# A change to a kernel

A Trainium2 kernel in Tile for eight cores. Each change is traced through the code before it is run; then its result is given, and at the end why.

## The inputs

From the reference program:

~~~python
D_MODEL = 1024
BATCH = 1
SEQ = 1024
DEPTH = 1
CTX_LEN = 256
GRID_W = 64
POOL_WIDTH = D_MODEL
POOL_GROUPS = 4
POOL_GROUP_DIM = POOL_WIDTH // POOL_GROUPS
POOL_WINDOWS = (2, 4, 8, 16)
N_HEADS = 16
QK_NOPE = 128
QK_ROPE = 64
V_DIM = 128
Q_LORA = 256
KV_LORA = 128
MLA_WIDTH = N_HEADS * V_DIM
ROPE_THETA = 10000.0
Q_BLOCK = 128
NORM_EPS = 1e-6
IN_SPLITS = (POOL_WIDTH, POOL_WIDTH, Q_LORA, KV_LORA + QK_ROPE, MLA_WIDTH, D_MODEL, D_MODEL)
IN_WIDTH = sum(IN_SPLITS)
kernel_name = "hybrid_pool_mla_prefix_dit_block"
_drawn_inputs = setup_float32
def setup_float32(seed: int = 0) -> dict:
    key = jax.random.key(0)
    ks = jax.random.split(key, 20)
    f32 = jnp.float32
    n = lambda k, shape, s: jax.random.normal(k, shape, f32) * s
    return {
        "x": n(ks[0], (BATCH, SEQ, D_MODEL), 1.0),
        "c": n(ks[1], (BATCH, D_MODEL), 1.0),
        "ctx": n(ks[2], (BATCH, CTX_LEN, D_MODEL), 1.0),
        "c_ctx": n(ks[3], (D_MODEL,), 1.0),
        "ada_w": n(ks[4], (DEPTH, D_MODEL, 3 * D_MODEL), D_MODEL ** -0.5),
        "ada_b": n(ks[5], (DEPTH, 3 * D_MODEL), 0.02),
        "norm_g": 1.0 + n(ks[6], (DEPTH, D_MODEL), 0.05),
        "w_in": n(ks[7], (DEPTH, D_MODEL, IN_WIDTH), D_MODEL ** -0.5),
        "b_gate": n(ks[8], (DEPTH, 2 * D_MODEL), 0.02),
        "w_pool": n(ks[9], (DEPTH, POOL_GROUPS, POOL_GROUP_DIM, POOL_GROUP_DIM), POOL_GROUP_DIM ** -0.5),
        "pool_scale": 1.0 + n(ks[10], (DEPTH, POOL_WIDTH), 0.1),
        "q_norm_g": 1.0 + n(ks[11], (DEPTH, Q_LORA), 0.05),
        "w_qb": n(ks[12], (DEPTH, Q_LORA, N_HEADS * (QK_NOPE + QK_ROPE)), Q_LORA ** -0.5),
        "kv_norm_g": 1.0 + n(ks[13], (DEPTH, KV_LORA), 0.05),
        "w_kvb": n(ks[14], (DEPTH, KV_LORA, N_HEADS * (QK_NOPE + V_DIM)), KV_LORA ** -0.5),
        "w_proj_pool": n(ks[15], (DEPTH, POOL_WIDTH, D_MODEL), POOL_WIDTH ** -0.5),
        "w_proj_mla": n(ks[16], (DEPTH, MLA_WIDTH, D_MODEL), MLA_WIDTH ** -0.5),
        "w_out": n(ks[17], (DEPTH, D_MODEL, D_MODEL), D_MODEL ** -0.5),
        "final_g": 1.0 + n(ks[18], (D_MODEL,), 0.05),
    }
def setup_float32(seed=0):
    import zlib
    import numpy as np
    out = dict(_drawn_inputs(seed))
    spreads = {}
    factors = {'ctx': 8.0,
     'ada_b': 4.093,
     'norm_g': 2.679,
     'b_gate': 8.0,
     'q_norm_g': 8.0,
     'kv_norm_g': 8.0}
    for name, (base, spread) in spreads.items():
        noise = np.random.default_rng([zlib.crc32(name.encode()), seed]).standard_normal(out[name].shape)
        drawn = base * np.exp(spread * noise) if base else spread * noise
        out[name] = __import__('jax').numpy.asarray(drawn.astype(out[name].dtype))
    for name, factor in factors.items():
        out[name] = (out[name] * factor).astype(out[name].dtype)
    return out
def setup_inputs():
    return {k: jnp.asarray(v).astype(jnp.bfloat16) for k, v in setup_float32(0).items()}
~~~

## The kernel

This version passes the check below. Parts that the changes do not touch are left out, as marked.

~~~python
import contextlib
import numpy as np
from concourse import mybir
import concourse.bass as bass
from concourse.libnrt import PhysicalAddress
from concourse.masks import make_identity
from concourse.replica_groups import get_dma_mask_from_physical, logical_to_physical_core_id
F32 = mybir.dt.float32
BF = mybir.dt.bfloat16
F16 = mybir.dt.float16
AF = mybir.ActivationFunctionType
ALU = mybir.AluOpType
AX = mybir.AxisListType
GROUPS = [list(range(8))]
SYNC = (mybir.DependencyClass.Sync, mybir.DependencyReason.DATA)
def input_shard_spec():
    cores = ("core_a", "core_b", "hbm")
    return {
        "ctx": (None, cores, None),
        "ada_w": (None, None, cores),
        "ada_b": (None, cores),
    }
def _tables():
    grid_w, half = 64, 32
    t_row = np.repeat(np.arange(16, dtype=np.float32), grid_w)
    t_col = np.tile(np.arange(grid_w, dtype=np.float32), 16)
# ... lines 27 to 32 left out
    kt = np.concatenate([cos, sin * sgn], axis=1).astype(np.float32)
# ... lines 34 to 55 left out
def kernel(tc, ins, outs):
    with contextlib.ExitStack() as es:
        E = mybir.EngineType
        es.enter_context(tc.manual_schedule(engines={E.PE, E.DVE, E.Activation, E.SP, E.Pool}))
        _body(tc, ins, outs, es)
def _body(tc, ins, outs, es):
# ... lines 62 to 64 left out
    w_in = ins["w_in"][0].rearrange("(k p) c -> p k c", p=128)
# ... lines 66 to 73 left out
    def s_tile(shape, dt, name):
        return ps0.tile(shape, dt, name=name, tag="s")
    vec = sb.tile([16, 128], BF, name="vec")
    vec1 = sb.tile([11, 128], BF, name="vec1")
    vec2 = sb.tile([11, 128], BF, name="vec2")
    def rows(ap):
        return ap.rearrange("(k p) -> k p", p=128)
    nc.sync.dma_start(out=vec[0:8, :], in_=rows(ins["c"][0]))
    nc.scalar.dma_start(out=vec[8:16, :], in_=rows(ins["c_ctx"]))
    ada = wp.tile([128, 8, 384], BF, name="ada", tag="wch")
# ... lines 84 to 86 left out
    xh = sb.tile([48, 1024], BF, name="xh")
    nc.scalar.dma_start(out=xh[0:32, :], in_=ins["ctx"][0])
    pid = nc.sync.partition_id()
    xo = sb.tile([128, 1024], BF, name="xo")
# ... lines 91 to 94 left out
    wqkv = wp.tile([128, 8, 448], BF, name="wqkv", tag="wch")
    nc.sync.dma_start(out=wqkv[:, 0:4, :], in_=w_in[:, 0:4, 2048:2496])
    ones_b = sb.tile([128, 512], BF, name="ones_b")
    nc.vector.memset(ones_b[:], 1.0)
    def po_alloc(shape, dt, name):
        return psr.tile(shape, dt, name=name, tag="po")
    def sm_alloc(shape, dt, name):
        return psr.tile(shape, dt, name=name, tag="sm")
    def dummies(n, w=512):
        pdm = psr.tile([128, 512], F32, name="pdm", tag="f")
        for _ in range(n):
            nc.tensor.matmul(pdm[:, 0:w], lhsT=ones_b[:, 0:128], rhs=ones_b[:, 0:w], start=True, stop=True, skip_group_check=True)
    dummies(4)
    idb = sb.tile([128, 128], BF, name="idb")
    make_identity(nc, idb[:])
    mhalf = sb.tile([128, 4], F32, name="mhalf")
    nc.gpsimd.memset(mhalf[:], -0.5)
    warm = sb.tile([128, 1], F32, name="warm")
# ... lines 113 to 115 left out
    idh = sb.tile([128, 128], F16, name="idh")
    nc.vector.tensor_copy(idh[:], idb[:])
    st = sb.tile([128, 8], F32, name="st")
    nc.vector.memset(st[:], 1.0)
    s3 = sb.tile([128, 4], F32, name="s3")
    nc.vector.memset(s3[:], 1.0)
    ones_h = sb.tile([128, 128], F16, name="ones_h")
# ... lines 123 to 126 left out
    qrp = sb.tile([128, 16, 128], F16, name="qrp")
    cka = sb.tile([128, 10, 129], F16, name="cka")
    nc.gpsimd.memset(qrp[:], 0.0)
    nc.gpsimd.memset(cka[:, :, 128:129], 1.0)
    def rsqrt(dst, src, eps=1e-6):
        nc.gpsimd.tensor_scalar(src, src, eps, None, ALU.add)
        nc.gpsimd.tensor_tensor(dst, src, mhalf[:, 0:1], ALU.pow)
    pv = s_tile([128, 16], BF, "pv")
    nc.tensor.transpose(pv[:], vec[:], idb[0:16, 0:16])
    vc = sb.tile([128, 16], F32, name="vc")
    nc.vector.tensor_copy(vc[:], pv[:])
    th = sb.tile([128, 16], F32, name="th")
    nc.scalar.activation(th[:], vc[:], AF.Tanh, scale=0.5)
    nc.vector.tensor_scalar(th[:], th[:], 0.5, 0.5, ALU.mult, ALU.add)
    sc = sb.tile([128, 2, 8], F16, name="sc")
# ... lines 142 to 145 left out
    vc1 = sb.tile([128, 11], F32, name="vc1")
# ... lines 147 to 154 left out
    adm = sb.tile([128, 3, 2], F32, name="adm")
    adm_i = nc.vector.tensor_tensor(adm[:], pa[:], vc1[:, 8:11].unsqueeze(2).to_broadcast([128, 3, 2]), ALU.add)
    pv2 = s_tile([128, 11], BF, "pv2")
    nc.tensor.transpose(pv2[:], vec2[:], idb[0:11, 0:11])
    vc2 = sb.tile([128, 11], F32, name="vc2")
    ps_half = sb.tile([128, 8], F32, name="ps_half")
    junk = sb.tile([128, 1024], BF, name="junk")
    junk2 = sb.tile([48, 1024], BF, name="junk2")
    nc.scalar.activation(junk[:], xo[:], AF.Square, scale=1.0 / 32, accum_out=st[:, 0:1])
    adg = sb.tile([128, 8, 6], F32, name="adg")
# ... lines 165 to 172 left out
    dgx = sb.tile([128, 128], F16, name="dgx")
    nc.vector.tensor_scalar(dgx[:], idh[:], st[:, 2:3], None, ALU.mult)
    dgh = sb.tile([48, 48], F16, name="dgh")
    nc.vector.tensor_scalar(dgh[:], idh[0:48, 0:48], st[0:48, 3:4], None, ALU.mult)
    nc.vector.tensor_copy(vc2[:], pv2[:])
    nc.vector.tensor_scalar(ps_half[:], vc2[:, 3:11], 0.5, None, ALU.mult)
    pxo = []
    for ks in ((0, 1, 2), (3, 4, 5, 6), (7,)):
        t = s_tile([128, len(ks), 128], F32, "pxo") if len(ks) > 1 else psr.tile([128, 1, 128], F32, name="pxo7", tag="sm")
        for n, k in enumerate(ks):
            nc.tensor.matmul(t[:, n, :], lhsT=xo[:, k * 128:(k + 1) * 128], rhs=dgx[:], start=True, stop=True)
            pxo.append(t[:, n, :])
    pxh = s_tile([128, 8, 48], F32, "pxh")
    for k in range(8):
        nc.tensor.matmul(pxh[:, k, :], lhsT=xh[:, k * 128:(k + 1) * 128], rhs=dgh[:], start=True, stop=True)
    def held(dma, src):
        tc.add_manual_dep(dma.ins, src.ins.name, mybir.DependencyInfo(*SYNC), reason="exchange goes first")
    held(nc.sync.dma_start(out=wqkv[:, 4:8, :], in_=w_in[:, 4:8, 2048:2496]), adm_i)
    tab = sb.tile([128, 1040], F16, name="tab")
    nc.sync.dma_start(out=tab[:], in_=d_tab[bass.ds(pid, 1)].rearrange("r p t -> (r p) t"))
    wqbt, wkvt = [], []
    for g in range(4):
        t = sb.tile([128, 2, 768], BF, name=f"wqb{g}")
        wqbt.append(t)
        t = sb.tile([128, 1024], BF, name=f"wkv{g}")
        wkvt.append(t)
    def load_g(g):
        d1 = nc.sync.dma_start(out=wqbt[g][:], in_=w_qb[:, :, g * 768:(g + 1) * 768])
        d2 = nc.sync.dma_start(out=wkvt[g][:], in_=ins["w_kvb"][0][:, g * 1024:(g + 1) * 1024])
        return [d1, d2]
    load_g(0)
    load_g(1)
    W = {}
    def load_w(nm, col, k0, dst=None, after=None, ah=0):
        t = dst if dst is not None else wp.tile([128, 8, 512], BF, name="wch", tag="wch")
        src = ins[nm][0].rearrange("(k p) c -> p k c", p=128)[:, k0:k0 + 8, col:col + 512]
        for hh in range(2):
            d = nc.sync.dma_start(out=t[:, hh * 4:(hh + 1) * 4, :], in_=src[:, hh * 4:(hh + 1) * 4, :])
            if after is not None and hh == ah:
                held(d, after)
        W[(nm, col, k0)] = t
    qan = sb.tile([128, 256], F16, name="qan")
    qaT = sb.tile([128, 2, 128], F16, name="qaT")
    qnT = sb.tile([128, 16, 128], F16, name="qnT", tag="A")
    qtT = sb.tile([128, 16, 128], F16, name="qtT")
    wkT = sb.tile([128, 16, 128], BF, name="wkT", tag="G")
    wqr = sb.tile([128, 2, 16, 64], BF, name="wqr", tag="B")
    qraw = sb.tile([128, 8, 128], F16, name="qraw", tag="D")
    rtmp = sb.tile([128, 8, 128], F16, name="rtmp", tag="E")
    ctmp = sb.tile([128, 8, 128], F16, name="ctmp", tag="F")
    bg = sb.tile([16, 128], BF, name="bg")
    bgT = sb.tile([128, 16], F32, name="bgT")
    fg = sb.tile([1, 1024], BF, name="fg")
    rot_t = tab[:, 384:512]
    nc.sync.dma_start(out=bg[:], in_=ins["b_gate"].rearrange("a (k p) -> (a k) p", p=128))
    nc.sync.dma_start(out=fg[:], in_=ins["final_g"].rearrange("(a d) -> a d", a=1))
    def q0(g):
        hs = slice(g * 4, g * 4 + 4)
        for k in range(2):
            nc.gpsimd.tensor_copy(wqr[:, k, hs], wqbt[g][:, k, :].rearrange("p (h c) -> p h c", c=192)[:, :, 128:192])
    def qA(g, alloc, copy):
        pw = alloc([128, 4, 128], BF, "pw")
        for j in range(4):
            nc.tensor.transpose(pw[:, j, :], wkvt[g][:, j * 256:j * 256 + 128], idb[:])
        copy(wkT[:, g * 4:g * 4 + 4, :], pw[:])
    scratch, scratch_rd = [], []
    def qB(g, alloc, copy, js=range(4)):
        pn = alloc([128, len(js), 128], F32, "pn")
        for n, j in enumerate(js):
            for k in range(2):
                m = nc.tensor.matmul(pn[:, n, :], lhsT=wqbt[g][:, k, j * 192:j * 192 + 128], rhs=qaT[:, k, :],
                                 start=(k == 0), stop=(k == 1))
                scratch.append(m.ins)
        scratch_rd.append(copy(qnT[:, g * 4 + js[0]:g * 4 + js[-1] + 1, :], pn[:]))
    def qC(g, alloc, copy, js=range(2)):
        pr = alloc([128, len(js), 128], F32, "pr")
        for n, j in enumerate(js):
            for k in range(2):
                m = nc.tensor.matmul(pr[:, n, :], lhsT=wqr[:, k, g * 4 + 2 * j:g * 4 + 2 * j + 2, :].rearrange("p a c -> p (a c)"),
                                 rhs=qaT[:, k, :], start=(k == 0), stop=(k == 1))
                scratch.append(m.ins)
        scratch_rd.append(copy(qraw[:, g * 2 + js[0]:g * 2 + js[-1] + 1, :], pr[:]))
    def qD(g, alloc, copy, js=range(4)):
        pt = alloc([128, len(js), 128], F32, "pt")
        for n, j in enumerate(js):
            h = g * 4 + j
            nc.tensor.matmul(pt[:, n, :], lhsT=wkT[:, h, :], rhs=qnT[:, h, :], start=True, stop=True)
        copy(qtT[:, g * 4 + js[0]:g * 4 + js[-1] + 1, :], pt[:])
    def qE(g, alloc, act, js=range(2)):
        n = len(js)
        gs = slice(g * 2 + js[0], g * 2 + js[-1] + 1)
        prr = alloc([128, n, 128], F32, "prr")
        nc.tensor.matmul(prr[:], lhsT=rot_t, rhs=qraw[:, gs, :], start=True, stop=True)
        cosb = tab[:, 128:256].unsqueeze(1).to_broadcast([128, n, 128])
        sinb = tab[:, 256:384].unsqueeze(1).to_broadcast([128, n, 128])
        eng = nc.gpsimd if act else nc.vector
        eng.tensor_tensor(ctmp[:, gs, :], qraw[:, gs, :], cosb, ALU.mult)
        if act:
            nc.scalar.copy(rtmp[:, gs, :], prr[:])
            eng.tensor_tensor(rtmp[:, gs, :], rtmp[:, gs, :], sinb, ALU.mult)
        else:
            eng.tensor_tensor(rtmp[:, gs, :], prr[:], sinb, ALU.mult)
        qv = qrp[:].rearrange("p (a two) t -> p a two t", two=2)
        eng.tensor_tensor(qv[0:64, gs, 0, :], ctmp[0:64, gs, :], rtmp[0:64, gs, :], ALU.add)
        eng.tensor_tensor(qv[64:128, gs, 1, :], ctmp[64:128, gs, :], rtmp[64:128, gs, :], ALU.add)
    kall = sb.tile([128, 8, 320], F16, name="kall")
    with tc.collective(replica_groups=GROUPS, shared_outs=[kall[:]], sems=1) as cc:
        AB = sb.tile([128, 2, 8, 2], F32, name="AB")
# ... lines 281 to 284 left out
        for hf in range(2):
            Dg = a1.tile([128, 4, 128], F16, name=f"Dg{hf}")
# ... lines 287 to 289 left out
        hx = sb.tile([128, 8, 176], F16, name="hx")
# ... lines 291 to 294 left out
        tmpc = sb.tile([128, 8, 48], F32, name="tmpc")
# ... lines 296 to 300 left out
        for n, k in enumerate((0, 3, 1, 4, 2, 5, 6, 7)):
            nc.tensor.matmul(pq[:], lhsT=hx[:, k, 8:136], rhs=wqkv[:, k, 256:448], start=(n == 0), stop=(n == 7))
        pc = s_tile([32, 192], F32, "pc")
        for k in range(8):
            nc.tensor.matmul(pc[:], lhsT=hx[:, k, 144:176], rhs=wqkv[:, k, 256:448], start=(k == 0), stop=(k == 7))
        pqq = s_tile([128, 256], F32, "pqq")
        def pqq_mm(ks):
            for k in ks:
                nc.tensor.matmul(pqq[:], lhsT=hx[:, k, 8:136], rhs=wqkv[:, k, 0:256], start=(k == 0), stop=(k == 7))
        pqq_mm(range(5))
        pay = sb.tile([128, 256], F16, name="pay")
        payc = sb.tile([32, 256], F16, name="payc")
        krr = sb.tile([128, 64], F32, name="krr")
        r3 = sb.tile([128, 3], F32, name="r3")
        nc.scalar.activation(junk[:, 0:128], pq[:, 0:128], AF.Square, scale=128 ** -0.5, accum_out=s3[:, 0:1])
        nc.vector.tensor_copy(krr[:], pq[:, 128:192])
        t1 = sb.tile([128, 64], F32, name="t1")
        t2 = sb.tile([128, 64], F32, name="t2")
# ... lines 319 to 328 left out
        rsqrt(r3[:, 1:2], s3[:, 1:2])
        q0(0)
        nc.vector.tensor_copy(pay[:, 192:256], pay[:, 128:192])
        nc.scalar.copy(payc[:, 0:192], pc[:])
        nc.scalar.copy(payc[:, 192:256], payc[:, 128:192])
        dgk = sb.tile([128, 128], F16, name="dgk")
        nc.vector.tensor_scalar(dgk[:], idh[:], r3[:, 0:1], None, ALU.mult)
        dgc = sb.tile([32, 32], F16, name="dgc")
        nc.vector.tensor_scalar(dgc[:], idh[0:32, 0:32], r3[0:32, 1:2], None, ALU.mult)
        ppr = s_tile([128, 160], F32, "ppr")
        ppt = s_tile([128, 160], F32, "ppt")
        nc.tensor.matmul(ppr[:, 0:128], lhsT=pay[:, 128:256], rhs=idh[:], start=True, stop=True)
        nc.tensor.matmul(ppr[:, 128:160], lhsT=payc[:, 128:256], rhs=idh[0:32, 0:32], start=True, stop=True)
        nc.tensor.matmul(ppt[:, 0:128], lhsT=pay[:, 0:128], rhs=dgk[:], start=True, stop=True)
        nc.tensor.matmul(ppt[:, 128:160], lhsT=payc[:, 0:128], rhs=dgc[:], start=True, stop=True)
        pqq_mm(range(5, 8))
        mine = sb.tile([128, 2, 160], F16, name="mine")
        nc.scalar.copy(mine[:, 1, :], ppr[:])
        mine_i = nc.vector.tensor_scalar(mine[:, 0, :], ppt[:], vc2[:, 2:3], None, ALU.mult)
        load_w("w_in", 2496, 0, after=mine_i, ah=1)
        inc = cc.remote_dma_broadcast_einops(kall[:], mine[:].rearrange("p a t -> p (a t)"),
                                             remote_sem=cc.sems[0], repeat="R p f -> S p R f")
        nc.scalar.activation(junk[:, 0:256], pqq[:], AF.Square, scale=1.0 / 16, accum_out=s3[:, 2:3])
        nc.scalar.copy(qan[:], pqq[:])
        rsqrt(r3[:, 2:3], s3[:, 2:3])
        q0(1)
        gbc = sb.tile([128, 1024], F32, name="gbc")
        for hf in range(2):
            pgb = psr.tile([128, 512], F32, name="pgb", tag=("po", "sm")[hf])
            nc.tensor.matmul(pgb[:], lhsT=ones_h[:], rhs=Dgs[hf][:].rearrange("p a b -> p (a b)"), start=True, stop=True)
            nc.scalar.copy(gbc[:, hf * 512:(hf + 1) * 512], pgb[:])
        qA(0, s_tile, nc.vector.tensor_copy)
        late_wk = []
        qA(1, s_tile, lambda o, i: late_wk.append((o, i)))
        dgq = sb.tile([128, 128], F16, name="dgq")
        nc.vector.tensor_scalar(dgq[:], idh[:], r3[:, 2:3], None, ALU.mult)
        g0 = psr.tile([128, 4, 128], F32, name="pg", tag="f")
        def gate0(k, js=range(4)):
            for j in js:
                nc.tensor.matmul(g0[:, j, :], lhsT=W[("w_in", 2496, 0)][:, k, j * 128:(j + 1) * 128], rhs=hx[:, k, 8:136],
                                 start=(k == 0 and j == 0), stop=False, skip_group_check=True)
        pqa = s_tile([128, 2, 128], F32, "pqa")
        for j in range(2):
            nc.tensor.matmul(pqa[:, j, :], lhsT=qan[:, j * 128:(j + 1) * 128], rhs=dgq[:], start=True, stop=True)
        for j in range(2):
            nc.vector.tensor_scalar(qaT[:, j, :], pqa[:, j, :], vc2[:, j:j + 1], None, ALU.mult)
        for o, i in late_wk:
            nc.vector.tensor_copy(o, i)
        gate0(0)
        gate0(1)
        qB(0, s_tile, nc.scalar.copy, (0, 1))
        qC(0, s_tile, nc.vector.tensor_copy, (0,))
        gate0(2, (0, 1))
        qD(0, s_tile, nc.scalar.copy, (0, 1))
        qE(0, s_tile, False, (0,))
        qB(0, po_alloc, nc.scalar.copy, (2, 3))
        qC(0, sm_alloc, nc.vector.tensor_copy, (1,))
        gate0(2, (2, 3))
        gate0(3)
        cc.wait_inc(cc.sems[0], inc, acquire=[kall[:]])
    mb = tab[:, 1024:1040].unsqueeze(1).to_broadcast([128, 8, 16])
    nc.gpsimd.tensor_tensor(tmpc[:, :, 32:48], tmpc[:, :, 32:48], AB[:, 1, :, 0:1].to_broadcast([128, 8, 16]), ALU.add)
    nc.gpsimd.tensor_tensor(hx[:, :, 0:8], tmpc[:, :, 32:40], mb[:, :, 0:8], ALU.mult)
    nc.gpsimd.tensor_tensor(hx[:, :, 136:144], tmpc[:, :, 40:48], mb[:, :, 8:16], ALU.mult)
    load_w("w_in", 3008, 0)
    load_g(2)
    load_w("w_in", 0, 0)
    load_g(3)
    load_w("w_in", 512, 0)
    load_w("w_in", 3520, 0)
    load_w("w_in", 1024, 0)
    wpool = sb.tile([128, 4, 2, 256], BF, name="wpool")
    nc.sync.dma_start(out=wpool[:], in_=ins["w_pool"][0].rearrange("g (k p) d -> p g k d", p=128))
    load_w("w_in", 1536, 0)
    wo = [sb.tile([128, 8, 512], BF, name=f"wo{i}") for i in range(2)]
    for i in range(2):
        load_w("w_out", 512 * i, 0, dst=wo[i])
    load_w("w_in", 4032, 0)
    for i in range(4):
        load_w("w_in", 4544 + 512 * i, 0)
    for i in range(2):
        load_w("w_proj_pool", 512 * i, 0)
    for k0 in range(2):
        for i in range(2):
            load_w("w_proj_mla", 512 * i, 8 * k0)
    kcx = sb.tile([128, 2, 2, 128], F16, name="kcx")
    kal4 = kall[:].rearrange("p r (a t) -> p a r t", a=2)
    for a in range(2):
        nc.scalar.copy(kcx[:, a].rearrange("p b t -> p (b t)").rearrange("p (r t) -> p r t", t=32),
                       kal4[:, a, :, 128:160])
    def key(a, kt):
        return kall[:, kt, a * 160:a * 160 + 128] if kt < 8 else kcx[:, a, kt - 8, :]
    es0.close()
    psS = es.enter_context(tc.psum_pool(name="psS", bufs=1, reuse_waits="tile"))
    S = psS.tile([128, 2, 10, 128], F32, name="S")
    Sbank = S[:].rearrange("p a k q -> p (a k q)")
    zT = sb.tile([128, 16, 128], BF, name="zT")
    gm2 = sb.tile([128, 16, 128], BF, name="gm2")
    gp2 = sb.tile([128, 8, 128], BF, name="gp2")
    H = {}
    s0_ins = []
    def scores(h, after4=None):
        for kt in (range(10) if h % 2 == 0 else (2, 3, 4, 5, 6, 7, 8, 9, 0, 1)):
            shared = (kt >= 8) if h % 2 == 0 else (kt < 2)
            if after4 is not None and kt == 4 - 2 * (1 - h % 2):
                after4()
            for a, q in enumerate((qtT, qrp)):
                m = nc.tensor.matmul(S[:, h % 2, kt, :], lhsT=key(a, kt), rhs=q[:, h, :], start=(a == 0), stop=(a == 1), skip_group_check=True)
                if h == 0:
                    s0_ins.append(m.ins)
                else:
                    for n in (("dsub1",) if shared else ("dmax", "dsub0", "dsub1")):
                        tc.declare_no_dep(m.ins, H[h - 1][n].ins, reason="other banks")
    def d_max(h):
        mx = at.tile([128, 128], BF, name="mx", tag="mx")
        d = nc.vector.tensor_reduce(mx[:], S[:, h % 2].rearrange("p k q -> p q k"), axis=AX.X, op=ALU.max)
        H[h] = dict(mx=mx, dmax=d)
        return d
    def p_maxT(h):
        pm = psr.tile([128, 128], BF, name="pm", tag="sm")
        nc.tensor.transpose(pm[:], H[h]["mx"][:], idb[:])
        H[h]["pm"] = pm
    def d_maxT(h):
        pm = H[h]["pm"]
        nm = at.tile([128, 1], F32, name="nm", tag="nm")
        nc.vector.reduce_max(nm[:], pm[:], axis=AX.X)
        D = at.tile([128, 128], BF, name="D", tag="D")
        nc.vector.tensor_scalar(D[:], idb[:], nm[:], None, ALU.mult)
        H[h]["D"] = D
    def p_bcast(h):
        pb = psr.tile([128, 128], F32, name="pb", tag="sm")
        nc.tensor.matmul(pb[:], lhsT=ones_b[:, 0:128], rhs=H[h]["D"][:], start=True, stop=True)
        mbc = at.tile([128, 128], F32, name="mbc", tag="mbc")
        nc.scalar.copy(mbc[:], pb[:])
        H[h]["pb"] = mbc
    def d_sub(h):
        sx = at.tile([128, 10, 128], F32, name="sx", tag="sx")
        parts = (slice(8, 10), slice(0, 8)) if h % 2 == 0 else (slice(0, 2), slice(2, 10))
        for n, b in enumerate(parts):
            nb = b.stop - b.start
            d = nc.vector.tensor_tensor(sx[:, b, :], S[:, h % 2, b, :], H[h]["pb"][:].unsqueeze(1).to_broadcast([128, nb, 128]), ALU.subtract)
            H[h][f"dsub{n}"] = d
            if h == 15:
                for m in pm_ins:
                    tc.declare_no_dep(d.ins, m.ins, reason="other banks")
        H[h]["sx"] = sx
    def a_exp(h):
        P = at.tile([128, 10, 128], BF, name="P", tag="P")
        nc.scalar.activation(P[:], H[h]["sx"][:], AF.Exp, scale=192 ** -0.5)
        H[h]["P"] = P
    def p_pv(h):
        po = psr.tile([128, 129], F32, name="po", tag="po")
        for kt in range(10):
            nc.tensor.matmul(po[:], lhsT=H[h]["P"][:, kt, :], rhs=cka[:, kt, :], start=(kt == 0), stop=(kt == 9))
        H[h]["po"] = po
    def d_rcp(h):
        ri = at.tile([128, 1], F32, name="ri", tag="ri")
        nc.vector.reciprocal(ri[:], H[h]["po"][:, 128:129])
        H[h]["ri"] = ri
    def a_oc(h):
        ri = H[h]["ri"]
        oc = at.tile([128, 128], F16, name="oc", tag="oc")
        nc.scalar.activation(oc[:], H[h]["po"][:, 0:128], AF.Copy, scale=ri[:])
        H[h]["oc"] = oc
    def p_oT(h):
        poT = psr.tile([128, 128], F16, name="poT", tag="po")
        nc.tensor.transpose(poT[:], H[h]["oc"][:], idh[:])
        H[h]["poT"] = poT
    def a_oT(h):
        poT = H[h]["poT"]
        ocT = at.tile([128, 128], F16, name="ocT", tag="ocT")
        nc.scalar.copy(ocT[:], poT[:])
        H[h]["ocT"] = ocT
    def p_wv(h):
        pz = psr.tile([128, 128], F32, name="pz", tag="po")
        g, j = h // 4, h % 4
        nc.tensor.matmul(pz[:], lhsT=wkvt[g][:, j * 256 + 128:j * 256 + 256], rhs=H[h]["ocT"][:], start=True, stop=True)
        H[h]["pz"] = pz
    def d_z(h):
        nc.vector.scalar_tensor_tensor(zT[:, h, :], H[h]["pz"][:], 0.5, gm2[:, h, :], ALU.mult, ALU.mult)
    def f_alloc(shape, dt, name):
        return psr.tile(shape, dt, name=name, tag="f")
    def f_gate(dst, base, g, part=None):
        w = W[("w_in", base, 0)]
        box = {} if part is None else {"p": part}
        def mm(j, k):
            def go():
                if not box:
                    box["p"] = f_alloc([128, 4, 128], F32, "pg")
                nc.tensor.matmul(box["p"][:, j, :], lhsT=w[:, k, j * 128:(j + 1) * 128], rhs=hx[:, k, 8:136],
                                 start=(k == 0), stop=(k == 7), skip_group_check=part is not None)
            return go
        def evac():
            tg = at.tile([128, 4, 128], F16, name="tg", tag="tg")
            xg = at.tile([128, 4, 128], F16, name="xg", tag="xg")
            nc.scalar.activation(tg[:], box["p"][:], AF.Tanh, scale=0.5)
            nc.scalar.copy(xg[:], box["p"][:])
            nc.gpsimd.tensor_tensor(tg[:], tg[:], xg[:], ALU.mult)
            if dst is gp2:
                nc.gpsimd.tensor_tensor(tg[:], tg[:], xg[:], ALU.add)
                nc.gpsimd.tensor_tensor(dst[:, g * 4:(g + 1) * 4, :], tg[:],
                                        ps_half[:, g * 4:(g + 1) * 4].unsqueeze(2).to_broadcast([128, 4, 128]), ALU.mult)
            else:
                nc.gpsimd.tensor_tensor(dst[:, g * 4:(g + 1) * 4, :], tg[:], xg[:], ALU.add)
        if part is not None:
            return [mm(j, k) for k in range(4, 8) for j in range(4)], evac
        return [mm(j, k) for j in range(4) for k in range(8)], evac
    uT = sb.tile([128, 8, 144], F32, name="uT")
    dT = sb.tile([128, 8, 128], F16, name="dT")
    zpT = sb.tile([128, 8, 128], BF, name="zpT")
    def pool_part(g):
        src = uT[:, 2 * g:2 * g + 2, :]
        width = 144
        for lv in range(g + 1):
            step = 1 << lv
            dst = a1.tile([128, 2, 144], F32, name=f"pl{lv % 2}", tag=f"pl{lv % 2}")
            width -= step
            nc.gpsimd.tensor_tensor(dst[:, :, 0:width], src[:, :, 0:width], src[:, :, step:step + width], ALU.add)
            src = dst
        o = 8 - (1 << g)
        m = a1.tile([128, 2, 128], F32, name="plm", tag="plm")
        cb = tab[:, 512 + g * 128:640 + g * 128].unsqueeze(1).to_broadcast([128, 2, 128])
        nc.gpsimd.tensor_tensor(m[:], src[:, :, o:o + 128], cb, ALU.mult)
        nc.gpsimd.tensor_tensor(dT[:, 2 * g:2 * g + 2, :], m[:], uT[:, 2 * g:2 * g + 2, 8:136], ALU.subtract)
    def f_u(tiles):
        box = {}
        def mm(n, ct, k):
            def go():
                if not box:
                    box["p"] = f_alloc([128, len(tiles), 144], F32, "pu")
                w = W[("w_in", 512 * (ct // 4), 0)]
                c0 = (ct % 4) * 128
                nc.tensor.matmul(box["p"][:, n, :], lhsT=w[:, k, c0:c0 + 128], rhs=hx[:, k, 0:144],
                                 start=(k == 0), stop=(k == 7))
            return go
        def evac():
            nc.scalar.copy(uT[:, tiles[0]:tiles[-1] + 1, :], box["p"][:])
            for g in range(4):
                if 2 * g + 1 in tiles:
                    pool_part(g)
        return [mm(n, ct, k) for n, ct in enumerate(tiles) for k in range(8)], evac
    def f_pool(hf):
        box = {}
        def mm(j, k):
            def go():
                if not box:
                    box["p"] = psr.tile([128, 4, 128], F32, name="pp", tag="sm")
                g, e = (hf * 4 + j) // 2, j % 2
                nc.tensor.matmul(box["p"][:, j, :], lhsT=wpool[:, g, k, e * 128:(e + 1) * 128], rhs=dT[:, 2 * g + k, :],
                                 start=(k == 0), stop=(k == 1))
            return go
        def evac():
            tp = a1.tile([128, 4, 128], F32, name="tp", tag="tp")
            nc.scalar.copy(tp[:], box["p"][:])
            nc.gpsimd.tensor_tensor(zpT[:, hf * 4:hf * 4 + 4, :], tp[:], gp2[:, hf * 4:hf * 4 + 4, :], ALU.mult)
        return [mm(j, k) for j in range(4) for k in range(2)], evac
    late = {}
    def lazy(name, shape, dt, tag):
        if name not in late:
            late[name] = sb.tile(shape, dt, name=name, tag=tag)
        return late[name]
    def f_m(i):
        w = W[("w_in", 4544 + 512 * i, 0)]
        box = {}
        def mm(j, k):
            def go():
                if not box:
                    box["p"] = f_alloc([128, 4, 128], F32, "pmg")
                nc.tensor.matmul(box["p"][:, j, :], lhsT=w[:, k, j * 128:(j + 1) * 128], rhs=hx[:, k, 8:136], start=(k == 0), stop=(k == 7))
            return go
        def evac():
            thm = lazy("thm", [128, 4, 512], F16, "A")
            for j in range(4):
                nc.scalar.activation(thm[:, i, j * 128:(j + 1) * 128], box["p"][:, j, :], AF.Tanh, scale=0.5, bias=bgT[:, i * 4 + j:i * 4 + j + 1])
        return [mm(j, k) for j in range(4) for k in range(8)], evac
    def f_pp(i):
        w = W[("w_proj_pool", 512 * i, 0)]
        box = {}
        def mm(j, k):
            def go():
                if not box:
                    box["p"] = f_alloc([128, 4, 128], F32, "py")
                nc.tensor.matmul(box["p"][:, j, :], lhsT=w[:, k, j * 128:(j + 1) * 128], rhs=zpT[:, k, :], start=(k == 0), stop=(k == 7))
            return go
        def evac():
            mgp = lazy("mgp", [128, 2, 512], BF, "B")
            yp = a1.tile([128, 512], F32, name="yp", tag="tp")
            yt = a1.tile([128, 512], F32, name="yt", tag="yt")
            nc.scalar.copy(yp[:], box["p"][:].rearrange("p a t -> p (a t)"))
            nc.gpsimd.tensor_tensor(yt[:], late["thm"][:, i, :], yp[:], ALU.mult)
            nc.gpsimd.tensor_tensor(mgp[:, i, :], yt[:], yp[:], ALU.add)
        return [mm(j, k) for j in range(4) for k in range(8)], evac
    fgb = sb.tile([128, 1024], BF, name="fgb")
    def f_fg(hf):
        box = {}
        def go():
            box["p"] = sm_alloc([128, 512], F32, "pfg")
            nc.tensor.matmul(box["p"][:], lhsT=ones_b[0:1, 0:128], rhs=fg[:, hf * 512:(hf + 1) * 512], start=True, stop=True)
        def evac():
            nc.scalar.copy(fgb[:, hf * 512:(hf + 1) * 512], box["p"][:])
        return [go], evac
    def qp(fn, g, *a, alloc=sm_alloc):
        return [lambda: fn(g, alloc, *a)], None
    CP = nc.scalar.copy
    fillers = {
        0: [f_gate(gm2, 2496, 0, g0)],
        1: [f_gate(gm2, 3008, 1), qp(qD, 1, CP)],
        2: [f_u([0, 1, 2]), qp(qA, 2, CP)],
        3: [f_u([3, 4, 5]), qp(qB, 2, CP)],
        4: [f_u([6, 7]), qp(qC, 2, CP)],
        5: [f_gate(gm2, 3520, 2), qp(qE, 2, True)],
        6: [f_gate(gp2, 1024, 0), qp(qA, 3, CP)],
        7: [f_gate(gp2, 1536, 1), qp(qB, 3, CP)],
        8: [f_gate(gm2, 4032, 3), qp(qC, 3, CP)],
        9: [f_m(0), qp(qD, 3, CP)],
        10: [f_m(1), qp(qE, 3, True)],
        11: [f_m(2), f_pool(0)],
        12: [f_m(3), f_pool(1)],
# ... lines 647 to 649 left out
    def fgroup(s, i):
        fs = fillers.get(s, [])
        if i == 0:
            return fs[0] if fs else ([], None)
        return [f for x in fs[1:] for f in x[0]], [x[1] for x in fs[1:] if x[1] is not None]
    pm_ins = []
    def pm_mm(hs, js=range(8)):
        for h in hs:
            for j in js:
                w = W[("w_proj_mla", 512 * (j // 4), 8 * (h // 8))]
                m = nc.tensor.matmul(Sbank[:, j * 128:(j + 1) * 128], lhsT=w[:, h % 8, (j % 4) * 128:(j % 4 + 1) * 128],
                                     rhs=zT[:, h, :], start=(h == 0 and j % 4 == 0), stop=(h == 15), skip_group_check=True)
                pm_ins.append(m)
                for d in ("dmax", "dsub0", "dsub1"):
                    if d in H.get(15, {}):
                        tc.declare_no_dep(m.ins, H[15][d].ins, reason="other banks")
    def keys_rows(g, alloc):
        pk = alloc([128, 5, 128], F16, "pk")
        for j in range(5):
            nc.tensor.transpose(pk[:, j, :], key(0, g * 5 + j), idh[:])
        nc.scalar.copy(cka[:, g * 5:(g + 1) * 5, 0:128], pk[:])
    def s_scratch(b):
        return lambda shape, dt, name: Sbank[:, b * 512:b * 512 + shape[1] * 128].rearrange("p (j t) -> p j t", t=128)
    pend = None
    for s in range(0, 16):
        def early():
            if s >= 2:
                p_oT(s - 2)
                a_oT(s - 2)
            if s == 2:
                qE(1, sm_alloc, True)
            if s == 5:
                qD(2, sm_alloc, CP)
        scores(s, early)
        if s == 0:
            del scratch[:], scratch_rd[:]
            qB(1, s_scratch(3), CP)
            qC(1, s_scratch(4), CP)
            rb, rc = (r.ins for r in scratch_rd)
            for m in scratch[8:] + s0_ins:
                tc.declare_no_dep(rb, m, reason="other banks")
            for m in scratch[:8] + s0_ins:
                tc.declare_no_dep(rc, m, reason="other banks")
            for m in scratch[8:]:
                tc.declare_no_dep(m, rb, reason="other banks")
            qE(0, po_alloc, True, (1,))
            qD(0, sm_alloc, CP, (2, 3))
            keys_rows(0, po_alloc)
        mm0, ev0 = fgroup(s, 0)
        mm1, ev1 = fgroup(s, 1)
        if 2 <= s:
            p_wv(s - 2)
        if pend is not None:
            pend()
        if s == 1:
            keys_rows(1, po_alloc)
            for f in mm1:
                f()
            mm1 = []
        if 1 <= s:
            a_exp(s - 1)
        for f in mm1:
            f()
        for e in ev1:
            e()
        na = 8 if s == 0 else 26 - 2 * len(mm1) if s < 2 else 26 - max(1, len(mm1))
        na = min(na, len(mm0) * 3 // 4)
        na = min(na, 22)
        nb = min(na + 3, len(mm0))
        for f in mm0[:na]:
            f()
        if s == 15:
            pm_mm((0, 1))
        if s == 1:
            pbg = psr.tile([128, 16], BF, name="pbg", tag="po")
            nc.tensor.transpose(pbg[:], bg[:], idb[0:16, 0:16])
        d = d_max(s)
        if s == 0:
            for m in scratch + [rb, rc]:
                tc.declare_no_dep(d.ins, m, reason="other banks")
        if s == 1:
            nc.vector.tensor_scalar(bgT[:], pbg[:], 0.5, None, ALU.mult)
        if s == 15:
            for m in pm_ins:
                tc.declare_no_dep(d.ins, m.ins, reason="other banks")
        if 2 <= s:
            d_z(s - 2)
        p_maxT(s)
        d_maxT(s)
        for f in mm0[na:nb]:
            f()
        if 1 <= s:
            p_pv(s - 1)
            d_rcp(s - 1)
        p_bcast(s)
        if 1 <= s:
            a_oc(s - 1)
        for f in mm0[nb:]:
            f()
        d_sub(s)
        if s == 15:
            pm_mm((2,))
# ... lines 752 to 754 left out
        if s == 5:
            q0(3)
        if s == 1:
            q0(2)
        if s in (9, 10, 11, 12):
            i, kk = (s - 9) // 2, ((s - 9) % 2) * 4
# ... lines 761 to 763 left out
    fall = [wp.tile([128, 8, 512], BF, name="fall", tag="wch") for _ in range(2)]
# ... lines 765 to 779 left out
    mgT = sb.tile([128, 8, 128], BF, name="mgT", tag="E")
    mgf = mgT[:].rearrange("p a t -> p (a t)")
    thm, mgp = late["thm"], late["mgp"]
    sf = sb.tile([128, 5], F32, name="sf")
    pieces = [(0, 512), (512, 768), (768, 1024)]
    py2 = [psr.tile([128, c1 - c0], F32, name="pw2", tag=t) for (c0, c1), t in zip(pieces, ("po", "f", "sm"))]
    reads = []
    def merge(q):
        sl = slice((q % 2) * 256, (q % 2) * 256 + 256)
        tm = at.tile([128, 256], BF, name="tm", tag="tm")
        reads.append(nc.vector.scalar_tensor_tensor(tm[:], thm[:, 2 + q // 2, sl], 1.0, Sbank[:, q * 256:(q + 1) * 256], ALU.add, ALU.mult))
        nc.vector.tensor_tensor(mgf[:, q * 256:(q + 1) * 256], tm[:], mgp[:, q // 2, sl], ALU.add)
# ... lines 792 to 803 left out
    def wo_mm(n, ks):
        c0, c1 = pieces[n]
        for k in ks:
            nc.tensor.matmul(py2[n][:], lhsT=mgT[:, k, :], rhs=wo[c0 // 512][:, k, c0 % 512:c0 % 512 + c1 - c0], start=False, stop=(k == 7))
# ... lines 808 to 812 left out
    yf = sb.tile([128, 1024], F32, name="yf")
    fin = sb.tile([128, 1024], BF, name="fin", tag="F")
# ... lines 815 to 822 left out
    dst = [fall[c0 // 512][:, :, c0 % 512:c0 % 512 + c1 - c0] for c0, c1 in cols]
    with tc.collective(replica_groups=GROUPS, shared_outs=[f[:] for f in fall], sems=4) as cc:
# ... lines 825 to 829 left out
        for arm in tc.SwitchCoreId([mybir.EngineType.Pool], n=128):
# ... lines 831 to 839 left out
            else:
                cc.wait_entry_barrier(synchronizes=[f[:] for f in fall])
                for n in range(4):
                    cc.wait_inc(cc.sems[n], sum(bin(m).count("1") for m in masks), acquire=[dst[n]])
    ov = out[0].rearrange("(r p) d -> p r d", p=128)
    with tc.If(pid == 0):
# ... lines 846 to 849 left out
~~~

## The check

Each version is built for the chip and then run in the instruction-level simulator with its race detector on. The run must end, and the outputs must be finite and agree with the reference within bounds. A version can fail by a data race, a semaphore race, a deadlock, NaN or inf, wrong values, a read of memory that it has not written, or a refusal by the build. The simulator fills memory that was never written with NaN and refuses most reads of bytes that still belong to an earlier tile. Tile gives a tile its slot at its first write; tiles of one tag take their slots in the order in which the code first writes them, while other ready work may be reordered; a deadlock over slots is found when the kernel is built.

## Change 1, to the kernel above

~~~diff
--- before.py
+++ after.py
@@ -196,12 +196,12 @@
         wqbt.append(t)
         t = sb.tile([128, 1024], BF, name=f"wkv{g}")
         wkvt.append(t)
-    def load_g(g):
+    def load_g(g, after=None):
         d1 = nc.sync.dma_start(out=wqbt[g][:], in_=w_qb[:, :, g * 768:(g + 1) * 768])
         d2 = nc.sync.dma_start(out=wkvt[g][:], in_=ins["w_kvb"][0][:, g * 1024:(g + 1) * 1024])
-        return [d1, d2]
+        if after is not None:
+            held(d1, after)
     load_g(0)
-    load_g(1)
     W = {}
     def load_w(nm, col, k0, dst=None, after=None, ah=0):
         t = dst if dst is not None else wp.tile([128, 8, 512], BF, name="wch", tag="wch")
@@ -211,6 +211,7 @@
             if after is not None and hh == ah:
                 held(d, after)
         W[(nm, col, k0)] = t
+    load_w("w_in", 2496, 0)
     qan = sb.tile([128, 256], F16, name="qan")
     qaT = sb.tile([128, 2, 128], F16, name="qaT")
     qnT = sb.tile([128, 16, 128], F16, name="qnT", tag="A")
@@ -345,35 +346,30 @@
         mine = sb.tile([128, 2, 160], F16, name="mine")
         nc.scalar.copy(mine[:, 1, :], ppr[:])
         mine_i = nc.vector.tensor_scalar(mine[:, 0, :], ppt[:], vc2[:, 2:3], None, ALU.mult)
-        load_w("w_in", 2496, 0, after=mine_i, ah=1)
         inc = cc.remote_dma_broadcast_einops(kall[:], mine[:].rearrange("p a t -> p (a t)"),
                                              remote_sem=cc.sems[0], repeat="R p f -> S p R f")
+        load_g(1, mine_i)
         nc.scalar.activation(junk[:, 0:256], pqq[:], AF.Square, scale=1.0 / 16, accum_out=s3[:, 2:3])
         nc.scalar.copy(qan[:], pqq[:])
         rsqrt(r3[:, 2:3], s3[:, 2:3])
-        q0(1)
         gbc = sb.tile([128, 1024], F32, name="gbc")
         for hf in range(2):
             pgb = psr.tile([128, 512], F32, name="pgb", tag=("po", "sm")[hf])
             nc.tensor.matmul(pgb[:], lhsT=ones_h[:], rhs=Dgs[hf][:].rearrange("p a b -> p (a b)"), start=True, stop=True)
             nc.scalar.copy(gbc[:, hf * 512:(hf + 1) * 512], pgb[:])
         qA(0, s_tile, nc.vector.tensor_copy)
-        late_wk = []
-        qA(1, s_tile, lambda o, i: late_wk.append((o, i)))
         dgq = sb.tile([128, 128], F16, name="dgq")
         nc.vector.tensor_scalar(dgq[:], idh[:], r3[:, 2:3], None, ALU.mult)
         g0 = psr.tile([128, 4, 128], F32, name="pg", tag="f")
         def gate0(k, js=range(4)):
             for j in js:
                 nc.tensor.matmul(g0[:, j, :], lhsT=W[("w_in", 2496, 0)][:, k, j * 128:(j + 1) * 128], rhs=hx[:, k, 8:136],
-                                 start=(k == 0 and j == 0), stop=False, skip_group_check=True)
+                                 start=(k == 0 and j == 0), stop=(k == 7), skip_group_check=True)
         pqa = s_tile([128, 2, 128], F32, "pqa")
         for j in range(2):
             nc.tensor.matmul(pqa[:, j, :], lhsT=qan[:, j * 128:(j + 1) * 128], rhs=dgq[:], start=True, stop=True)
         for j in range(2):
             nc.vector.tensor_scalar(qaT[:, j, :], pqa[:, j, :], vc2[:, j:j + 1], None, ALU.mult)
-        for o, i in late_wk:
-            nc.vector.tensor_copy(o, i)
         gate0(0)
         gate0(1)
         qB(0, s_tile, nc.scalar.copy, (0, 1))
@@ -384,8 +380,10 @@
         qB(0, po_alloc, nc.scalar.copy, (2, 3))
         qC(0, sm_alloc, nc.vector.tensor_copy, (1,))
         gate0(2, (2, 3))
-        gate0(3)
+        for k in range(3, 8):
+            gate0(k)
         cc.wait_inc(cc.sems[0], inc, acquire=[kall[:]])
+    q0(1)
     mb = tab[:, 1024:1040].unsqueeze(1).to_broadcast([128, 8, 16])
     nc.gpsimd.tensor_tensor(tmpc[:, :, 32:48], tmpc[:, :, 32:48], AB[:, 1, :, 0:1].to_broadcast([128, 8, 16]), ALU.add)
     nc.gpsimd.tensor_tensor(hx[:, :, 0:8], tmpc[:, :, 32:40], mb[:, :, 0:8], ALU.mult)
@@ -426,9 +424,9 @@
     gm2 = sb.tile([128, 16, 128], BF, name="gm2")
     gp2 = sb.tile([128, 8, 128], BF, name="gp2")
     H = {}
-    s0_ins = []
-    def scores(h, after4=None):
-        for kt in (range(10) if h % 2 == 0 else (2, 3, 4, 5, 6, 7, 8, 9, 0, 1)):
+    s0_ins, s1_ins = [], []
+    def scores(h, after4=None, kts=None):
+        for kt in kts or (range(10) if h % 2 == 0 else (2, 3, 4, 5, 6, 7, 8, 9, 0, 1)):
             shared = (kt >= 8) if h % 2 == 0 else (kt < 2)
             if after4 is not None and kt == 4 - 2 * (1 - h % 2):
                 after4()
@@ -437,8 +435,11 @@
                 if h == 0:
                     s0_ins.append(m.ins)
                 else:
+                    if kts:
+                        s1_ins.append(m.ins)
                     for n in (("dsub1",) if shared else ("dmax", "dsub0", "dsub1")):
-                        tc.declare_no_dep(m.ins, H[h - 1][n].ins, reason="other banks")
+                        if n in H[h - 1]:
+                            tc.declare_no_dep(m.ins, H[h - 1][n].ins, reason="other banks")
     def d_max(h):
         mx = at.tile([128, 128], BF, name="mx", tag="mx")
         d = nc.vector.tensor_reduce(mx[:], S[:, h % 2].rearrange("p k q -> p q k"), axis=AX.X, op=ALU.max)
@@ -471,6 +472,9 @@
             if h == 15:
                 for m in pm_ins:
                     tc.declare_no_dep(d.ins, m.ins, reason="other banks")
+            if h == 0:
+                for m in s1_ins + scratch + [r.ins for r in scratch_rd]:
+                    tc.declare_no_dep(d.ins, m, reason="other banks")
         H[h]["sx"] = sx
     def a_exp(h):
         P = at.tile([128, 10, 128], BF, name="P", tag="P")
@@ -508,7 +512,7 @@
         nc.vector.scalar_tensor_tensor(zT[:, h, :], H[h]["pz"][:], 0.5, gm2[:, h, :], ALU.mult, ALU.mult)
     def f_alloc(shape, dt, name):
         return psr.tile(shape, dt, name=name, tag="f")
-    def f_gate(dst, base, g, part=None):
+    def f_gate(dst, base, g, part=None, kouter=False):
         w = W[("w_in", base, 0)]
         box = {} if part is None else {"p": part}
         def mm(j, k):
@@ -516,7 +520,7 @@
                 if not box:
                     box["p"] = f_alloc([128, 4, 128], F32, "pg")
                 nc.tensor.matmul(box["p"][:, j, :], lhsT=w[:, k, j * 128:(j + 1) * 128], rhs=hx[:, k, 8:136],
-                                 start=(k == 0), stop=(k == 7), skip_group_check=part is not None)
+                                 start=(k == 0 and (j == 0 or not kouter)), stop=(k == 7), skip_group_check=kouter)
             return go
         def evac():
             tg = at.tile([128, 4, 128], F16, name="tg", tag="tg")
@@ -531,7 +535,9 @@
             else:
                 nc.gpsimd.tensor_tensor(dst[:, g * 4:(g + 1) * 4, :], tg[:], xg[:], ALU.add)
         if part is not None:
-            return [mm(j, k) for k in range(4, 8) for j in range(4)], evac
+            return [], evac
+        if kouter:
+            return [mm(j, k) for k in range(8) for j in range(4)], evac
         return [mm(j, k) for j in range(4) for k in range(8)], evac
     uT = sb.tile([128, 8, 144], F32, name="uT")
     dT = sb.tile([128, 8, 128], F16, name="dT")
@@ -632,8 +638,8 @@
     CP = nc.scalar.copy
     fillers = {
         0: [f_gate(gm2, 2496, 0, g0)],
-        1: [f_gate(gm2, 3008, 1), qp(qD, 1, CP)],
-        2: [f_u([0, 1, 2]), qp(qA, 2, CP)],
+        1: [f_gate(gm2, 3008, 1, None, True), qp(qA, 1, CP)],
+        2: [f_u([0, 1, 2]), qp(qD, 1, CP)],
         3: [f_u([3, 4, 5]), qp(qB, 2, CP)],
         4: [f_u([6, 7]), qp(qC, 2, CP)],
         5: [f_gate(gm2, 3520, 2), qp(qE, 2, True)],
@@ -670,31 +676,51 @@
         nc.scalar.copy(cka[:, g * 5:(g + 1) * 5, 0:128], pk[:])
     def s_scratch(b):
         return lambda shape, dt, name: Sbank[:, b * 512:b * 512 + shape[1] * 128].rearrange("p (j t) -> p j t", t=128)
+    scores(0)
+    fillers[0][0][1]()
+    dm0 = d_max(0)
+    del scratch[:], scratch_rd[:]
+    qB(1, s_scratch(3), CP)
+    qC(1, s_scratch(4), CP)
+    rb, rc = (r.ins for r in scratch_rd)
+    for m in scratch:
+        tc.declare_no_dep(m, dm0.ins, reason="other banks")
+    for r in (rb, rc):
+        for m in s0_ins + [dm0.ins]:
+            tc.declare_no_dep(r, m, reason="other banks")
+    for m in scratch[8:]:
+        tc.declare_no_dep(rb, m, reason="other banks")
+        tc.declare_no_dep(m, rb, reason="other banks")
+    for m in scratch[:8]:
+        tc.declare_no_dep(rc, m, reason="other banks")
+    qE(0, po_alloc, True, (1,))
+    qD(0, sm_alloc, CP, (2, 3))
+    keys_rows(0, po_alloc)
+    scores(1, None, (2, 3, 4))
+    p_maxT(0)
+    d_maxT(0)
+    scores(1, None, (5, 6, 7, 8, 9))
+    mm1st, ev1st = fillers[1][0]
+    for f in mm1st[:4]:
+        f()
+    p_bcast(0)
+    for f in mm1st[4:8]:
+        f()
+    fillers[1][0] = (mm1st[8:], ev1st)
+    d_sub(0)
     pend = None
-    for s in range(0, 16):
+    for s in range(1, 16):
         def early():
             if s >= 2:
                 p_oT(s - 2)
                 a_oT(s - 2)
             if s == 2:
                 qE(1, sm_alloc, True)
+            if s == 3:
+                qA(2, sm_alloc, CP)
             if s == 5:
                 qD(2, sm_alloc, CP)
-        scores(s, early)
-        if s == 0:
-            del scratch[:], scratch_rd[:]
-            qB(1, s_scratch(3), CP)
-            qC(1, s_scratch(4), CP)
-            rb, rc = (r.ins for r in scratch_rd)
-            for m in scratch[8:] + s0_ins:
-                tc.declare_no_dep(rb, m, reason="other banks")
-            for m in scratch[:8] + s0_ins:
-                tc.declare_no_dep(rc, m, reason="other banks")
-            for m in scratch[8:]:
-                tc.declare_no_dep(m, rb, reason="other banks")
-            qE(0, po_alloc, True, (1,))
-            qD(0, sm_alloc, CP, (2, 3))
-            keys_rows(0, po_alloc)
+        scores(s, early, (0, 1) if s == 1 else None)
         mm0, ev0 = fgroup(s, 0)
         mm1, ev1 = fgroup(s, 1)
         if 2 <= s:
@@ -712,7 +738,7 @@
             f()
         for e in ev1:
             e()
-        na = 8 if s == 0 else 26 - 2 * len(mm1) if s < 2 else 26 - max(1, len(mm1))
+        na = 26 - max(1, len(mm1))
         na = min(na, len(mm0) * 3 // 4)
         na = min(na, 22)
         nb = min(na + 3, len(mm0))
@@ -724,9 +750,6 @@
             pbg = psr.tile([128, 16], BF, name="pbg", tag="po")
             nc.tensor.transpose(pbg[:], bg[:], idb[0:16, 0:16])
         d = d_max(s)
-        if s == 0:
-            for m in scratch + [rb, rc]:
-                tc.declare_no_dep(d.ins, m, reason="other banks")
         if s == 1:
             nc.vector.tensor_scalar(bgT[:], pbg[:], 0.5, None, ALU.mult)
         if s == 15:
~~~

### Trace

1. Hunks in order.
 - `load_g(g, after=None)` can hold `d1`. `load_g(1)` leaves its early place, and `load_w("w_in", 2496, 0)` moves up (tag `wch`).
 - Inside the collective, `load_g(1, mine_i)` replaces that load. `q0(1)` moves past the collective. `qA(1)` with `late_wk` is removed. `gate0` runs k = 0..7 into `g0` (tag `f`).
 - `scores` gains `kts` and `s1_ins`, and its exemptions test for presence. `d_sub(0)` gains exemptions.
 - `f_gate` gains `kouter`; with `part` it returns no matmuls.
 - Fillers 1 and 2 change: `qA(1)`, then `qD(1)`. `qA(2)` goes into `early` at s = 3.
 - Head 0 becomes a prologue. The loop starts at 1, `scores` at s = 1 covers kt 0 and 1, and the count `na` loses its special cases.

2. Does the earlier weight load upset the `wch` slots? First writes were `ada`, `wqkv`, 2496, 3008, and they still are. The slot count is in omitted lines. Should 2496 need the slot of `ada`, the readers of `ada` lead to `adm_i`, on which the preceding `wqkv[:, 4:8, :]` load on SP already waits. None of them needs a later SP load, so no cycle follows.

3. Are the bytes of `wqbt[1]` and `wkvt[1]` written before use? Both DMAs are now traced after `mine_i`.
 - The first printed readers are `q0(1)`, after the `with` block, then `qB(1)` and `qA(1)`.
 - `mine_i` needs `ppt` and `vc2`, which come from group-0 and exchange data, not from group 1. `held` therefore closes no loop.
 - `d2` carries no hold, but its destination is a fresh named tile and its readers take a data dependency on it.
 - The dropped return list has no printed user: `load_g(2)` and `load_g(3)` ignore it.

4. Is `wqr` for group 1 ready for `qC(1)`? `q0(1)` writes `wqr[:, k, 4:8]` on Pool before `qC(1, s_scratch(4), CP)` is traced, and the copy reads and writes SBUF only. For `wkT[:, 4:8]`, `qA(1)` runs in `mm1` at s = 1. `qD(1)` runs in `mm1` at s = 2. `scores(4)` first needs `qtT` head 4. For group 2, `early` at s = 3 writes `wkT[:, 8:12]`, `qB(2)` follows at s = 3, and `qD(2)` comes at s = 5. In `scores(3)` the trigger is kt == 4, a member of the odd order, so `early` does fire.

5. Does `g0` accumulate correctly? Its shape is 4 x 128 fp32 = 2048 bytes, one bank.
 - k = 0, j = 0 starts and clears the bank's bits. j = 1..3 find clear bits and overwrite. k = 1..7 add.
 - Calls are k 0, 1, 2 for j (0,1), 2 for j (2,3), then 3..7: all 32 products once. The old filler k 4..7 now returns `[]`, so nothing is doubled.
 - No other tag `f` tile is first written between `g0` and its evacuation.

6. Does the `kouter` gate work the same? The list is k-outer with 32 entries: entries 0..3 are k = 0, 4..7 are k = 1, and the remaining 24 run at s = 1. Only j = 0, k = 0 starts; the others land in one tile through the shared `box`. Its slot was held by `g0`, whose readers, the tanh and the copy, are traced earlier by `fillers[0][0][1]()`. At s = 1 `mm0` has 24 entries: na = min(25, 18) = 18 and nb = 21, so entries 18..20 and 21..23 follow. Other gates keep `start=(k == 0)` per j, sequential groups.

7. Banks of `S`. Each parity has 1280 fp32 columns and a bank has 512. Bank 0 holds S[0] kt 0..3, bank 1 kt 4..7, and bank 2 kt 8, 9 plus S[1] kt 0, 1. Bank 3 holds S[1] kt 2..5 and bank 4 kt 6..9. The scratch is columns 1536..2047 for `qB(1)`, bank 3, and 2048..2303 for `qC(1)`, bank 4.

8. Do the new exemptions remove a needed order?
 - `scratch` has 8 + 4 matmuls. Without an edge to `dm0` (banks 0..2) they touch banks 3 and 4.
 - `rb` reads bank 3, so dropping `s0_ins`, `dm0` and `scratch[8:]` is sound. `rc` reads bank 4; dropping `scratch[:8]` is sound too. The real edges, `scratch[:8]` to `rb` and `scratch[8:]` to `rc`, stay.
 - `scores(1, None, (2, 3, 4))` writes bank 3. Only `dmax` of head 0 is exempt, since `if n in H[h - 1]` skips the absent subtractions. The edge from `rb` remains. Kt 5 also waits on `rb`, kt 6..9 on `rc`.
 - `d_sub(0)` reads bank 2 for kt 8, 9 and banks 0, 1 for kt 0..7. It drops `s1_ins`, which at that time holds kt 2..9 only, and the scratch accesses: all banks 3, 4.

9. Bank 2 is the sensitive one. Could kt 0, 1 of head 1 overwrite or collide with head 0? They are issued at s = 1 after `d_sub(0)`, with `shared` true, so only `dsub1` (banks 0, 1) is exempt. `dmax` and `dsub0`, both bank 2 readers, still order them. Their `start=True` clears bank 2's bits, but head 0's sums are complete and bits are not data. `d_max(1)` waits for all of head 1's writes.

10. Does the split `scores` call lose anything? `early` is not reached for kts (0, 1), as kt never equals 4, but at s = 1 its body does nothing. The union (2,3,4), (5..9), (0,1) is ten tiles. At s = 2 the exemptions against H[1] concern banks 2..4 for kt 0..7, and kt 8, 9 keep `dmax` and `dsub0`; for odd h, `dsub0` is kt 0, 1 in bank 2.

11. Operands of head 1: `qtT[:, 1]` comes from `qD(0, ..., (0, 1))` and `qrp` heads 0, 1 from `qE(0, ..., (0,))`, both before the prologue. Heads 2, 3 come from the prologue's `qE` and `qD`, and are needed at s = 2 and 3.

12. Can the queues cycle? PE: scores 0, scratch, `qE`, `qD`, keys, scores 1, with `p_maxT(0)` waiting for DVE's `dm0`. ACT: gate copies, `rb`, `rc`, `rtmp`, `qD` copy, keys, `mbc`. DVE: `dm0`, maximum, `D`, `d_sub(0)`. Each wait points to something traced earlier. The `sm` slots go `pt`, `pm`, `pb`, then `pw`, and every reader is traced before the next user's write. In s = 3 the `pw` of `qA(2)` follows `pb` of head 2, already copied by an earlier ACT instruction.

13. Lines 761 to 763, which presumably set `pend`, are left out. At s = 1 `pend` is `None`; the head-0 evacuation was called by hand, and `gm2` heads 0..3 are written before `d_z(0)` at s = 2. `a_exp(0)` finds `H[0]["sx"]`.

14. Weighing: no printed line leaves a byte unwritten, a bank shared without an edge, or a queue cycle. The riskiest new access is head 1 scored into bank 3 while head 0 is still being reduced. It is closed by the bank split and by the kept `rb` edge; bank 2 is closed by the kept `dmax` and `dsub0` edges. The remaining doubt lies in omitted pool sizes. The forecast is that the version passes.

Verdict before the run: it passes the check (chance of passing: 84 in 100).

### Result

The version passed the check.

## Why change 1 passed

A near version read memory that it had not written, or went out of bounds:

~~~text
concourse.bass_interp.WorkerFailure: Worker process crashed during simulation: 1 (exit code 1), 5 (exit code 1), 6 (exit code 1), 8 (exit code 1)
Worker 1 raised RuntimeError: Attempt to read data for sbuf tensor wqb1_269 (id: 38) accessed memory that's uninitialized
(The other workers' errors are in this exception's `raised`, and on stderr.)
~~~

From that version to this one:

~~~diff
--- before.py
+++ after.py
@@ -349,4 +349,5 @@
         inc = cc.remote_dma_broadcast_einops(kall[:], mine[:].rearrange("p a t -> p (a t)"),
                                              remote_sem=cc.sems[0], repeat="R p f -> S p R f")
+        load_g(1, mine_i)
         nc.scalar.activation(junk[:, 0:256], pqq[:], AF.Square, scale=1.0 / 16, accum_out=s3[:, 2:3])
         nc.scalar.copy(qan[:], pqq[:])
@@ -388,5 +389,4 @@
     nc.gpsimd.tensor_tensor(hx[:, :, 0:8], tmpc[:, :, 32:40], mb[:, :, 0:8], ALU.mult)
     nc.gpsimd.tensor_tensor(hx[:, :, 136:144], tmpc[:, :, 40:48], mb[:, :, 8:16], ALU.mult)
-    load_g(1, mine_i)
     load_w("w_in", 3008, 0)
     load_g(2)
@@ -639,6 +639,6 @@
     fillers = {
         0: [f_gate(gm2, 2496, 0, g0)],
-        1: [f_gate(gm2, 3008, 1, None, True), qp(qD, 1, CP)],
-        2: [f_u([0, 1, 2]), qp(qA, 2, CP)],
+        1: [f_gate(gm2, 3008, 1, None, True), qp(qA, 1, CP)],
+        2: [f_u([0, 1, 2]), qp(qD, 1, CP)],
         3: [f_u([3, 4, 5]), qp(qB, 2, CP)],
         4: [f_u([6, 7]), qp(qC, 2, CP)],
@@ -717,4 +717,6 @@
             if s == 2:
                 qE(1, sm_alloc, True)
+            if s == 3:
+                qA(2, sm_alloc, CP)
             if s == 5:
                 qD(2, sm_alloc, CP)
~~~

The easiest place to break is the first use of `wqbt[1]`. The rule comes from the code and the message: the DMA that fills a tile must be traced before its first reader, or that reader has no writer to wait for.

In the passing version `load_g(1, mine_i)` stands inside the collective, ahead of `q0(1)`, which follows the `with` block. `q0(1)` copies from `wqbt[g]` on Pool, so it takes a dependency on `d1`. The hold on `mine_i` only delays the load.

The near version had `load_g(1, mine_i)` after the writes of `hx[:, :, 0:8]` and `hx[:, :, 136:144]`, hence behind `q0(1)`. Its message says `wqb1_269` was read uninitialized; the reader is not named, but `q0(1)` is the only printed reader of `wqbt[1]` traced ahead of that load.

That version also had no `qA(1)` at all: filler 1 was `qD(1)`, whose `lhsT=wkT[:, h, :]` for heads 4 to 7 no one had written. The passing fillers put `qA(1)` first and `qD(1)` one step later. Whether the near version would also have stopped there is not run.

The other risk, head 1 scored beside head 0, holds because kt 2 to 9 of head 1 lie in banks 3 and 4, the copies `rb` and `rc` keep their edges, and kt 0 and 1 in bank 2 still wait on head 0's `dmax` and `dsub0`.

On a chip. No chip run of this version is shown, and a pass in the simulator leaves that open.

The trace in hindsight. The forecast was right. Step 3 decided it: it found both loads traced ahead of `q0(1)`, `qB(1)` and `qA(1)`. Step 4 closed the second risk by placing `qA(1)` at s = 1 and `qD(1)` at s = 2. No step's conclusion is false. One phrase in step 3 is not borne out: no printed line takes group-0 weights into `ppt` or `vc2`. `ppt` is built from `pay`, `payc`, `dgk` and `dgc`, and `vc2` from `vec2`. The conclusion that `held` closes no loop does not need that phrase. The recounts agree: 32 gate products, 8 + 4 scratch matmuls, 24 remaining gate entries split 18, 3 and 3, and the bank split at columns 1024, 1536 and 2048. Step 2 rested on an unprinted slot count and on left-out readers of `ada`, and step 13 presumed that left-out lines set `pend`. The pass settles both as far as building and simulating go.

To carry over. When a load is delayed or a stage moved between fillers, list every reader of each group's tiles in trace order, and check that the load and each intermediate producer such as `qA(1)` still exist and come before the first reader.
